# A change to a kernel

A Trainium2 kernel in Tile. Each change is traced through the code before it is run; then its result is given, and at the end why.

## The inputs

From the reference program:

~~~python
D_MODEL = 1024
BATCH = 1
SEQ = 256
DEPTH = 2
GRID_W = 64
CTX_LEN = 256
HEAD_DIM = 64
A_HEADS = 6
A_KV_HEADS = 2
WINDOW = 128
B_HEADS = 4
NA_ROWS = 8
NA_COLS = 16
C_HEADS = 6
C_KV_HEADS = 2
MIX_WIDTH = (A_HEADS + B_HEADS + C_HEADS) * HEAD_DIM
Q_BLOCK = 128
ROPE_BASE = 10000.0
N_EXPERTS = 16
N_EXPERT_GROUPS = 4
TOP_K = 2
D_EXPERT = 512
EXPERT_BLOCK = 512
N_MOD = 6
LN_EPS = 1e-6
QK_EPS = 1e-6
NEG_INF = -1e30
DEEPNORM_ALPHA = (2 * DEPTH) ** 0.25
DEEPNORM_BETA = (8 * DEPTH) ** -0.25
PROJ_SIZES = (A_HEADS * HEAD_DIM, A_KV_HEADS * HEAD_DIM, A_KV_HEADS * HEAD_DIM,
              B_HEADS * HEAD_DIM, B_HEADS * HEAD_DIM, B_HEADS * HEAD_DIM,
              C_HEADS * HEAD_DIM, C_KV_HEADS * HEAD_DIM, C_KV_HEADS * HEAD_DIM)
PROJ_WIDTH = sum(PROJ_SIZES)
VALUE_SLOTS = (2, 5, 8)
kernel_name = 'hybrid_dit_parallel_heads_grouped_moe'
_drawn_inputs = setup_inputs
def setup_inputs(seed: int = 0) -> dict:
    key = jax.random.key(seed)
    ks = jax.random.split(key, 21)
    nrm = jax.random.normal
    f32 = jnp.float32
    col_scale = np.concatenate([np.full((s,), DEEPNORM_BETA if i in VALUE_SLOTS else 1.0, np.float32)
                                for i, s in enumerate(PROJ_SIZES)])
    return {
        'x': nrm(ks[0], (BATCH, SEQ, D_MODEL), f32),
        'c': nrm(ks[1], (BATCH, D_MODEL), f32),
        'ctx': nrm(ks[2], (BATCH, CTX_LEN, D_MODEL), f32),
        'c_ctx': nrm(ks[3], (D_MODEL,), f32),
        'w_in': nrm(ks[4], (DEPTH, D_MODEL, PROJ_WIDTH), f32) * (D_MODEL ** -0.5) * jnp.asarray(col_scale),
        'w_out': nrm(ks[5], (DEPTH, MIX_WIDTH, D_MODEL), f32) * (MIX_WIDTH ** -0.5 * DEEPNORM_BETA),
        'sink': 0.5 * nrm(ks[6], (DEPTH, A_HEADS), f32),
        'rpb': 0.1 * nrm(ks[7], (DEPTH, B_HEADS, 2 * NA_ROWS - 1, 2 * NA_COLS - 1), f32),
        'q_gain': 1.0 + 0.05 * nrm(ks[8], (DEPTH, HEAD_DIM), f32),
        'k_gain': 1.0 + 0.05 * nrm(ks[9], (DEPTH, HEAD_DIM), f32),
        'w_ada': nrm(ks[10], (DEPTH, D_MODEL, N_MOD * D_MODEL), f32) * (0.1 * D_MODEL ** -0.5),
        'b_ada': 0.01 * nrm(ks[11], (DEPTH, N_MOD * D_MODEL), f32),
        'ln1_g': 1.0 + 0.05 * nrm(ks[12], (DEPTH, D_MODEL), f32),
        'ln1_b': 0.01 * nrm(ks[13], (DEPTH, D_MODEL), f32),
        'ln2_g': 1.0 + 0.05 * nrm(ks[14], (DEPTH, D_MODEL), f32),
        'ln2_b': 0.01 * nrm(ks[15], (DEPTH, D_MODEL), f32),
        'w_router': nrm(ks[16], (D_MODEL, N_EXPERTS), f32) * (D_MODEL ** -0.5),
        'router_bias': 0.01 * nrm(ks[17], (N_EXPERTS,), f32),
        'w1': nrm(ks[18], (DEPTH, N_EXPERTS, D_MODEL, D_EXPERT), f32) * (D_MODEL ** -0.5),
        'w3': nrm(ks[19], (DEPTH, N_EXPERTS, D_MODEL, D_EXPERT), f32) * (D_MODEL ** -0.5),
        'w2': nrm(ks[20], (DEPTH, N_EXPERTS, D_EXPERT, D_MODEL), f32) * (D_EXPERT ** -0.5 * DEEPNORM_BETA),
    }
def setup_inputs(seed=0):
    import zlib
    import numpy as np
    out = dict(_drawn_inputs(seed))
    spreads = {}
    factors = {'sink': 38.277, 'rpb': 22.873, 'q_gain': 8.0, 'k_gain': 5.395}
    for name, (base, spread) in spreads.items():
        noise = np.random.default_rng([zlib.crc32(name.encode()), seed]).standard_normal(out[name].shape)
        drawn = base * np.exp(spread * noise) if base else spread * noise
        out[name] = jnp.asarray(drawn.astype(out[name].dtype))
    for name, factor in factors.items():
        out[name] = (out[name] * factor).astype(out[name].dtype)
    return out
~~~

## The kernel

This version passes the check below. Parts that the changes do not touch are left out, as marked.

~~~python
from contextlib import ExitStack
import numpy as np
import concourse.bass as bass
import concourse.tile as tile
from concourse import mybir
from concourse._compat import with_exitstack
F32 = mybir.dt.float32
F32R = mybir.dt.float32r
BF16 = mybir.dt.bfloat16
I32 = mybir.dt.int32
U32 = mybir.dt.uint32
AF = mybir.ActivationFunctionType
ALU = mybir.AluOpType
AX = mybir.AxisListType
PSUM = bass.MemoryType.PSUM
DRAM = bass.MemoryType.DRAM
P = 128
D = 1024
KT = 8
L = 2
NT_LAT = 2
GRID_W = 64
N_TOK = 512
HD = 64
NE = 16
DE = 512
CAP = (112, 64)
ALPHA = float((2 * L) ** 0.25)
EPS = 1e-6
NEG = -1e30
RPB_W = 127
BIG_TOK = 16384.0
RING_A = 3
ADA_EARLY = 2
RING_U = 4
RING_B = 3
DEPTH = 4
PACE = 8
A_ORDER = (0, 3, 1, 4, 2, 5)
CONSTS = {}
_off = 0
for _n, _w in (("ident", 128), ("bmask", 64), ("sel", 2), ("cosx", 128), ("sinx", 128), ("iota", 128),               ("ig", 4), ("ie", 16), ("aux", 4), ("tri", 128), ("maskA", 256), ("ones", 128)):
    if _n == "tri":
        N_KEEP = _off
    CONSTS[_n] = (_off, _w)
    _off += _w
N_CONST = _off
def const_blob():
    c = np.zeros((P, N_CONST), np.float32)
    def put(name, a):
        o, w = CONSTS[name]
        c[:, o:o + w] = a
# ... lines 53 to 56 left out
    m1 = np.where(i[None, :] >= i[:, None], 0.0, NEG)
# ... lines 58 to 68 left out
    put("ones", 1.0)
    put("aux", i[:, None] + P * np.arange(4)[None, :] - BIG_TOK)
    put("sel", (i[:, None] % 32 == np.arange(2)[None, :]).astype(np.float32))
    put("ig", np.arange(4))
# ... lines 73 to 75 left out
def layers(ctx: ExitStack, tc: tile.TileContext, x_in, x_ctx, c_in, w_in, w_out, w_ada, rows_in, lnv, sink, gains, rpbp,
           w_router, rbias, w1, w3, w2, consts, ln2c, bcol_in, out, dbg=None):
    nc = tc.nc
    V, S, G, T = nc.vector, nc.scalar, nc.gpsimd, nc.tensor
    def dump(name, ap):
        if dbg is not None and name in dbg:
            nc.sync.dma_start(dbg[name], ap)
    cpool = ctx.enter_context(tc.tile_pool(name="const", bufs=1))
    xpool = ctx.enter_context(tc.tile_pool(name="xs", bufs=1))
    ring = ctx.enter_context(tc.tile_pool(name="ring", bufs=RING_A))
    ringu = ctx.enter_context(tc.tile_pool(name="ringu", bufs=RING_U))
    wsp = ctx.enter_context(tc.tile_pool(name="wsp", bufs=3))
    sm = ctx.enter_context(tc.tile_pool(name="sm", bufs=6))
    dpool = ctx.enter_context(tc.tile_pool(name="dram", bufs=1, space=DRAM))
    cst = cpool.tile([P, N_KEEP], F32, name="cst")
    cT = cpool.tile([P, KT, 2], F32, name="cT")
    S.dma_start(cT, c_in)
    xs = xpool.tile([P, 4, D], F32, name="xs")
    nc.sync.dma_start(cst, consts[:, :N_KEEP])
    def cc(name):
        o, w = CONSTS[name]
        return cst[:, o:o + w]
# ... lines 98 to 100 left out
    cbf = cpool.tile([P, P + N_CONST - N_KEEP], BF16, name="cbf")
    G.tensor_copy(cbf[:, :P], ident)
    c2 = ringu.tile([P, 2048], F32, tag="wu", name="c2")[:, :N_CONST - N_KEEP]
    S.dma_start(c2, consts[:, N_KEEP:])
    G.tensor_copy(cbf[:, P:], c2)
    def cb(name):
        o, w = CONSTS[name]
        return cbf[:, P + o - N_KEEP:P + o - N_KEEP + w]
    identb = cbf[:, :P]
    identr = cpool.tile([P, P], F32R, name="identr")
# ... lines 111 to 113 left out
    sinkb = cpool.tile([P, L * 6], F32, name="sinkb")
    G.dma_start(sinkb, sink.partition_broadcast(P))
    nsink = cpool.tile([P, L * 6], F32, name="nsink")
    G.tensor_scalar(out=nsink, in0=sinkb, scalar1=-1.0, scalar2=None, op0=ALU.mult)
    gainb = cpool.tile([P, L, 4, HD], F32, name="gainb")
    G.dma_start(gainb.rearrange("p l f d -> p (l f d)"), gains.partition_broadcast(P))
    rbb = cpool.tile([P, NE], F32, name="rbb")
    G.dma_start(rbb, rbias.partition_broadcast(P))
    wr = cpool.tile([P, KT, NE], F32, name="wr")
    G.dma_start(wr, w_router)
    epsc = cpool.tile([P, 1], F32, name="epsc")
    V.memset(epsc, EPS)
    csil = cpool.tile([P, KT, 32], F32, name="csil")
    V.memset(csil, 0.0)
    S.activation(out=csil[:, :, 0:2], in_=cT, func=AF.Silu)
    lncol = cpool.tile([P, 2, KT], F32, name="lncol")
    G.dma_start(lncol, ln2c)
    zeros = cpool.tile([P, 128], F32, name="zeros")
    V.memset(zeros, 0.0)
    def zero_rows(a):
        n = a.shape[0] * a.shape[1] // (P * 128)
        return S.dma_start(a.rearrange("(p a) (b c) -> p (a b) c", p=P, c=128),
                           zeros[:, None, :].to_broadcast([P, n, 128]))
    def unit(src, pool=ring, tag="w"):
        t = pool.tile([P, 2048], F32, tag=tag, name="w")
        keep["unit"] = nc.sync.dma_start(t, src)
        return t
    def split_w(w, n=1024):
        h = wsp.tile([P, n], F32R, tag="wh", name="wh")
        lo = wsp.tile([P, n], F32R, tag="wl", name="wl")
        S.copy(h, w)
        V.tensor_tensor(out=lo, in0=w, in1=h.bitcast(F32), op=ALU.subtract)
        return h, lo
    def mm3(out_, ah, al, bh, bl, start, stop):
        T.matmul(out_, ah, bh, start=start, stop=False)
        T.matmul(out_, ah, bl, start=False, stop=False)
        T.matmul(out_, al, bh, start=False, stop=stop)
    def rsqrt(v, n):
        yi = sm.tile([P, n], I32, tag="rs_i", bufs=2, name="yi")
        V.tensor_scalar(out=yi, in0=v.bitcast(I32), scalar1=1, scalar2=None, op0=ALU.logical_shift_right)
        y = sm.tile([P, n], F32, tag="rs_y", bufs=2, name="y")
        V.tensor_scalar(out=y.bitcast(I32), in0=yi, scalar1=-1.0, scalar2=float(0x5F3759DF), op0=ALU.mult,
                        op1=ALU.add)
        for _ in range(3):
            a = sm.tile([P, n], F32, tag="rs_a", bufs=2, name="a")
            V.tensor_tensor(out=a, in0=y, in1=y, op=ALU.mult)
            b = sm.tile([P, n], F32, tag="rs_b", bufs=2, name="b")
            V.scalar_tensor_tensor(out=b, in0=a, scalar=-0.5, in1=v, op0=ALU.mult, op1=ALU.mult)
            y2 = sm.tile([P, n], F32, tag="rs_y", bufs=2, name="y2")
# ... lines 163 to 165 left out
    def stats(r):
        st = sm.tile([P, 2, 6], F32, tag="bnst", name="st")
        for j in range(2):
            V.bn_stats(out=st[:, j], in_=r[j])
        mv = sm.tile([P, 2], F32, tag="bnmv", name="mv")
        V.bn_aggr(out=mv, in_=st)
        sd = sm.tile([P, 1], F32, tag="sd", name="sd")
        S.activation(out=sd, in_=mv[:, 1:2], func=AF.Sqrt, bias=epsc)
        ve = sm.tile([P, 1], F32, tag="ve", name="ve")
        V.tensor_scalar(out=ve, in0=mv[:, 1:2], scalar1=EPS, scalar2=None, op0=ALU.add)
        def rstd():
            y = sm.tile([P, 1], F32, tag="ny", name="y")
            V.reciprocal(y, sd)
            a = sm.tile([P, 1], F32, tag="na", name="a")
            V.scalar_tensor_tensor(out=a, in0=y, scalar=y, in1=ve, op0=ALU.mult, op1=ALU.mult)
            V.tensor_scalar(out=a, in0=a, scalar1=-0.5, scalar2=1.5, op0=ALU.mult, op1=ALU.add)
            V.tensor_tensor(out=y, in0=y, in1=a, op=ALU.mult)
            nmr = sm.tile([P, 1], F32, tag="nmr", name="nmr")
            V.scalar_tensor_tensor(out=nmr, in0=mv[:, 0:1], scalar=-1.0, in1=y, op0=ALU.mult, op1=ALU.mult)
            return y, nmr
        return mv[:, 0:1], rstd
    def bcast(pool, src_row, name):
        t = pool.tile([P, D], F32, tag=name, name=name)
        G.dma_start(t.rearrange("p (g c) -> p g c", g=4), src_row)
        return t
    half = [slice(0, 512), slice(512, 1024)]
    toep = dpool.tile([L * 4, GRID_W, 7, GRID_W], F32, name="toep")
    def spread_bias(lh):
        tc.keep_in_program_order(S.dma_start(toep[lh].rearrange("q r k -> r q k"),
                    bass.AP(rpbp.tensor, (lh * 15 + 4) * RPB_W + 63, [[RPB_W, 7], [-1, GRID_W], [1, GRID_W]])))
    modd = [dpool.tile([4, P, 256], F32, name=f"modd{l}") for l in range(L)]
    def mod_row(l, v, r):
        return modd[l][v].rearrange("(g r) c -> r g c", r=32)[r].partition_broadcast(P)
    def ln_row(l, i):
        return lnv[l, i].rearrange("(g c) -> g c", g=4).partition_broadcast(P)
    ucol = [[cpool.tile([P, 2, KT], F32, name=f"ucol{l}{v}") for v in range(2)] for l in range(L)]
    def row_vec(l, v):
        t = adar.tile([P, 256], F32, tag="vec", name="vec")
        tc.keep_in_program_order(
            G.dma_start(t, rows_in[l, v].rearrange("(g c) -> g c", g=4).unsqueeze(1).broadcast_to([4, 32, 256])))
        return t
    def ada(l, v, ps, tag):
        base = row_vec(l, v)
        row = adar.tile([P, 256], F32, tag="row", name="row")
        for u in range(4):
            w = unit(w_ada[l, v, u])
            acc = ps().tile([P, 512], F32, tag=tag, name="ada")
# ... lines 213 to 216 left out
            if u == 0 and v in (1, 2, 4, 5):
                V.scalar_tensor_tensor(out=row, in0=acc[:, 0:256], scalar=1.0, in1=base, op0=ALU.add,
                                       op1=ALU.add)
            else:
                V.tensor_tensor(out=row, in0=acc[:, 0:256], in1=base if u == 0 else row, op=ALU.add)
            if u < 3:
                yield
        if v < 2:
            acc = ps().tile([P, 512], F32, tag=tag, name="adat")
# ... lines 226 to 231 left out
        elif v == 3:
            keep["sh2"] = row
        elif v == 4:
            g2 = adar.tile([P, 256], F32, tag="row2", name="g2", bufs=1)
            V.tensor_tensor(out=g2, in0=row, in1=row_vec(l, 6), op=ALU.mult)
            G.dma_start(modd[l][1], g2)
            b2 = adar.tile([P, 256], F32, tag="row2", name="b2", bufs=1)
            V.tensor_tensor(out=b2, in0=row, in1=row_vec(l, 7), op=ALU.mult)
            V.tensor_tensor(out=b2, in0=b2, in1=keep["sh2"], op=ALU.add)
            G.dma_start(modd[l][2], b2)
        else:
            G.dma_start(modd[l][3], row)
    ysum = [dpool.tile([n * P, D], F32, name=f"ysum{l}") for l, n in enumerate((4, 2))]
    first_units = []
    keep = {}
    adar = ctx.enter_context(tc.tile_pool(name="adar", bufs=2))
    bcol = adar.tile([P, 256], F32, tag="row2", name="bcol", bufs=1)[:, :2 * KT].rearrange("p (v k) -> p v k", v=2)
    S.dma_start(bcol, bcol_in)
    def ada_first(b, ps, tag, place):
        for v in (1, 0):
            w = place(w_ada[0, v, b])
            acc = ps.tile([P, 512], F32, tag=tag, name="ada")
# ... lines 254 to 258 left out
            row = adar.tile([P, 256], F32, tag="row", name="row")
            V.tensor_copy(row, acc[:, 0:256])
            acc = ps.tile([P, 512], F32, tag=tag, name="adat")
# ... lines 262 to 267 left out
    def ada_steps(ps, tag, todo):
        for a, v in todo:
            yield from ada(a, v, ps, tag)
            if (a, v) == (1, 1):
                fold_norm()
            yield
    def all_of(steps):
        for _ in steps:
            pass
    def fold_norm():
        sc, sh = ucol[1]
        t = sm.tile([P, 2, KT], F32, tag="fold", name="fold")
        V.tensor_tensor(out=t, in0=sc, in1=lncol[:, 1][:, None, :].to_broadcast([P, 2, KT]), op=ALU.mult)
        V.tensor_tensor(out=sh, in0=sh, in1=t, op=ALU.add)
        V.tensor_tensor(out=sc, in0=sc, in1=lncol[:, 0][:, None, :].to_broadcast([P, 2, KT]), op=ALU.mult)
    def pre_moe(l, sb, sr):
        last = l == L - 1
        n_out = 2 if last else 4
        n_q = n_out * P
        with ExitStack() as st, ExitStack() as su:
            with ExitStack() as sa:
                now = {}
                more_ada = ada_steps(lambda: now["ps"], "s", [(a, v) for a in range(l, L) for v in (range(2, 6) if a == l else range(ADA_EARLY))])
                ap_ = sa.enter_context(tc.tile_pool(name="attn", bufs=1, side="right"))
                qkt = {}
                vt = ap_.tile([P, 4, 512], F32, name="vt")
                wk = sa.enter_context(tc.tile_pool(name="wk", bufs=2, side="right"))
                att = xs if not last else xs[:, 2:4]
                heads = {"A": 6, "B": 4, "C": 6}
                col0 = {"A": 0, "B": 384, "C": 640}
# ... lines 298 to 305 left out
                def evac(out_, in_):
                    nev[0] += 1
                    if nev[0] % 2:
                        S.copy(out_, in_)
                    else:
                        V.tensor_copy(out_, in_)
                class Bank:
                    def __init__(self, key):
                        self.grp, self.b, self.h0, self.h1 = banks[key]
                        self.nb = 1 if self.b < 2 else 2
                        self.nh = self.h1 - self.h0
                        self.o = None
                        self.nm = sm.tile([P, self.nb, self.nh], F32, tag="nm", name="nm", bufs=3)
                        self.z = sm.tile([P, self.nb, self.nh], F32, tag="z", name="z", bufs=3)
                def scores(ps, bk, h):
                    grp, b, nb = bk.grp, bk.b, bk.nb
                    qk, nq = qkt[grp], heads[grp]
                    kv = h if grp == "B" else h % 2
                    kh, kl = nq + kv, nq + (8 - nq) + kv // 2
                    r = slice(64 * (kv % 2), 64 * (kv % 2) + 64)
                    s = ps.tile([P, 512], F32, tag="s", name="s")
# ... lines 327 to 338 left out
                    mx = sm.tile([P, 2], F32, tag="mx", name="mx")
# ... lines 340 to 347 left out
                    p_ = wk.tile([P, 512], F32, tag="p", name="p", bufs=3)
# ... lines 349 to 353 left out
                def values(ps, po, bk, h, p_):
# ... lines 355 to 357 left out
                    if bk.o is None:
                        bk.o = po.tile([P, 512], F32, tag="o", name="o")
                    tp = ps.tile([P, 512], F32, tag="s", name="ptp")
                    for k in range(4):
                        T.transpose(tp[:, k * P:(k + 1) * P], p_[:, k * P:(k + 1) * P], ident)
                    pt = wk.tile([P, 512], F32, tag="pt", name="pt", bufs=3)
# ... lines 364 to 372 left out
                    if bk.grp == "A":
                        es = sm.tile([P, nb, nh], F32, tag="es", name="es", bufs=2)
# ... lines 375 to 378 left out
                    rz = sm.tile([P, nb, nh], F32, tag="rz", name="rz", bufs=2)
# ... lines 380 to 385 left out
                def drain(ps, po, keep_n):
                    while len(pend) > keep_n:
                        values(ps, po, *pend.pop(0))
                def blocks(keys, depth):
                    for key in keys:
                        if key in banks:
                            bk = Bank(key)
                            for h in range(bk.h0, bk.h1):
                                pend.append((bk, h, scores(now["ps"], bk, h)))
                                drain(now["ps"], now["po"], depth)
                                yield
                wq = sa.enter_context(tc.tile_pool(name="wq", bufs=2, side="right"))
                u_hl = [[ringu.tile([P, 2048], F32, tag="wu", name="u").bitcast(F32R).rearrange("p (k c) -> p k c", k=KT)
                         for _ in range(2)] for r in range(2)]
                with ExitStack() as sp:
                    ctab = sp.enter_context(tc.tile_pool(name="ctab", bufs=1, side="right")).tile(
                        [P, 2, 4, HD], F32, name="ctab")
                    wp = sp.enter_context(tc.tile_pool(name="wp", bufs=2, side="right"))
                    pp = sp.enter_context(tc.tile_pool(name="pp", bufs=4, space=PSUM))
                    ps = sp.enter_context(tc.tile_pool(name="ps", bufs=3, space=PSUM))
                    po = sp.enter_context(tc.tile_pool(name="po", bufs=1, space=PSUM))
                    if l == 0:
                        early = [ap_.tile([P, 5120], F32, tag=tag, name="early") for tag in ("qkAB", "qkC")]
                        early = [t[:, u * 2048:u * 2048 + 2048] for t in early for u in range(2)]
                        def place(src):
                            if not early:
                                return unit(src)
                            t = early.pop(0)
                            nc.sync.dma_start(t, src)
                            return t
# ... lines 416 to 420 left out
                    def modulate(k2):
                        for r in range(2):
# ... lines 423 to 425 left out
                            tp = ps.tile([P, 512], F32, tag="s", name="xtp")
# ... lines 427 to 431 left out
                            uf = wp.tile([P, 512], F32, tag="wa", name="uf")
# ... lines 433 to 446 left out
                    def rope(src, t, h0, h1, ca, sn):
                        n = h1 - h0
                        sh = src[:, h0 * HD:h1 * HD]
                        t1 = wp.tile([P, 512], F32, tag="wa", name="t1")
                        t2 = wp.tile([P, 512], F32, tag="wb", name="t2")
# ... lines 452 to 460 left out
                    def finish(grp, t, src, lo, rs=None):
# ... lines 462 to 464 left out
                        if grp not in qkt:
                            qkt[grp] = ap_.tile([P, 10, N_TOK], F32R, tag="qkC" if grp == "C" else "qkAB",
# ... lines 467 to 485 left out
                        hl = wq.tile([P, 1280], F32R, tag="hl", name="hl")
# ... lines 487 to 500 left out
                        while a < n:
                            m = min(4, n - a)
                            tp = now["ps"].tile([P, 512], F32R, tag="s", name="qtp")
# ... lines 504 to 509 left out
                    def project(grp):
                        lo = lows[grp]
                        acc = [pp.tile([P, 512], F32, tag="pp", name=f"pj{t}") for t in range(4)]
# ... lines 513 to 531 left out
                        for t in range(4):
                            c = wq.tile([P, 512], F32, tag="wc", name="pc", bufs=4)
# ... lines 534 to 536 left out
                        if grp == "C":
                            ss = sm.tile([P, 4, 8], F32, tag="ss", name="ss", bufs=1)
                            if last:
                                V.memset(ss, 1.0)
                            for t in range(4):
                                sq = wp.tile([P, 512], F32, tag="wb", name="sq")
# ... lines 543 to 552 left out
                    def tidy():
                        if todo:
                            finish(*todo.pop(0))
# ... lines 556 to 583 left out
                with ExitStack() as sp:
                    wk2 = sp.enter_context(tc.tile_pool(name="wk2", bufs=1, side="right"))
                    ps = sp.enter_context(tc.tile_pool(name="ps_b", bufs=6, space=PSUM))
                    po = sp.enter_context(tc.tile_pool(name="po_b", bufs=2, space=PSUM))
                    o_hl = [ringu.tile([P, 2048], F32, tag="wu", name="o").bitcast(F32R).rearrange(
                        "p (x k c) -> p x k c", x=2, k=KT) for _ in range(n_out)]
                    bt = wk2.tile([P, 2, 4, 256], F32, name="bias")
# ... lines 591 to 612 left out
                    for t in range(n_out):
                        for a in range(0, KT, 4):
                            tp = ps.tile([P, 512], F32, tag="s", name="otp")
# ... lines 616 to 624 left out
                    if l > 0:
                        lg, lb = [wk2.tile([P, D], F32, name=f"lnb{i}") for i in range(2)]
# ... lines 627 to 631 left out
            rt = sr.enter_context(tc.tile_pool(name="rt", bufs=1, side="right"))
            bcp = st.enter_context(tc.tile_pool(name="bc", bufs=1, side="right"))
            tmp = st.enter_context(tc.tile_pool(name="tmp", bufs=2, side="right"))
            wos = su.enter_context(tc.tile_pool(name="wos", bufs=1))
            u2d = dpool.tile([n_out * P, D], F32, name=f"u2d{l}")
            aff = sm.tile([P, n_out, NE], F32, tag="aff", bufs=1, name="aff")
            mods = {}
            def load_mods(r):
                mods[r] = [bcast(bcp, mod_row(l, v, r), f"mod{v}") for v in range(3)]
# ... lines 641 to 644 left out
            pp = st.enter_context(tc.tile_pool(name="po", bufs=4, space=PSUM))
            pt2 = st.enter_context(tc.tile_pool(name="po2", bufs=2, space=PSUM))
            lgt = st.enter_context(tc.tile_pool(name="po3", bufs=1, space=PSUM)).tile([P, 512], F32, name="lgt")
            whl = []
            def w_half(kt):
                if kt % 2 == 0:
                    whl.append(unit(w_out[l, kt // 2]))
                w = whl[kt // 2][:, kt % 2 * 1024:kt % 2 * 1024 + 1024]
                if kt < 3:
                    return split_w(w)
                h = wos.tile([P, 1024], F32R, name=f"h{kt}")
                lo = wos.tile([P, 1024], F32R, name=f"l{kt}")
                S.copy(h, w)
                V.tensor_tensor(out=lo, in0=w, in1=h.bitcast(F32), op=ALU.subtract)
                return h, lo
            def product(t, n, kt, acc):
                wh, wl = ws[kt]
                mm3(acc, o_hl[t][:, 0, kt], o_hl[t][:, 1, kt], wh[:, half[n]], wl[:, half[n]],
                    start=(kt == 0), stop=(kt == 7))
            def residual(t, n, z, acc):
                V.tensor_tensor(out=z[:, half[n]], in0=acc, in1=mods[t // 2][0][:, half[n]], op=ALU.mult)
                V.scalar_tensor_tensor(out=z[:, half[n]], in0=xs[:, t, half[n]], scalar=ALPHA, in1=z[:, half[n]],
                                       op0=ALU.mult, op1=ALU.add)
            def post_norm(t, z):
                _, gg, bb = mods[t // 2]
                mean, rstd = stats([z[:, h] for h in half])
                u2 = tmp.tile([P, D], F32, tag="u2", name="u2")
# ... lines 672 to 685 left out
            def router(t, u2):
                for hf in range(2):
                    tp = pt2.tile([P, 512], F32, tag="tp", name="u2p")
# ... lines 689 to 691 left out
                    ut = tmp.tile([P, 512], F32, tag="u2t", name="ut")
# ... lines 693 to 699 left out
            for t in range(n_out):
                acc = [pp.tile([P, 512], F32, tag="acc", name="oacc") for n in range(2)]
                z = tmp.tile([P, D], F32, tag="z", name="z")
# ... lines 703 to 716 left out
                if t == n_out - 1:
                    su.close()
                    ringb = sb.enter_context(tc.tile_pool(name="ringb", bufs=RING_B))
# ... lines 720 to 724 left out
    def route(l, aff, nt, mp, ps):
        cap = CAP[l]
        sh = [P, nt, NE]
        tt = lambda nm, shape=sh, dt=F32: mp.tile(shape, dt, name=nm)
        sel = tt("sel")
        gs, g2 = tt("gs", [P, nt, 8]), tt("g2", [P, nt, 4])
        G.memset(gs, 4 * NEG)
        V.tensor_tensor(out=sel, in0=aff, in1=rbb[:, None, :].to_broadcast(sh), op=ALU.add)
        s4 = sel.rearrange("p t (g e) -> p (t g) e", e=4)
        hi, lo = tt("hi", [P, nt * 4, 2]), tt("lo", [P, nt * 4, 2])
        V.tensor_tensor(out=hi, in0=s4[:, :, 0::2], in1=s4[:, :, 1::2], op=ALU.max)
        V.tensor_tensor(out=lo, in0=s4[:, :, 0::2], in1=s4[:, :, 1::2], op=ALU.min)
        g2f = g2.rearrange("p t g -> p (t g)")
        h1 = tt("h1", [P, nt * 4])
        V.tensor_tensor(out=h1, in0=hi[:, :, 0], in1=hi[:, :, 1], op=ALU.min)
        V.tensor_tensor(out=g2f, in0=lo[:, :, 0], in1=lo[:, :, 1], op=ALU.max)
        V.tensor_tensor(out=hi[:, :, 0], in0=hi[:, :, 0], in1=hi[:, :, 1], op=ALU.max)
        V.tensor_tensor(out=g2f, in0=g2f, in1=h1, op=ALU.max)
        V.tensor_tensor(out=gs[:, :, 0:4], in0=hi[:, :, 0].rearrange("p (t g) -> p t g", g=4), in1=g2, op=ALU.add)
        def top(src, key):
            m8, i8 = tt(f"m8{key}", [P, nt, 8]), tt(f"i8{key}", [P, nt, 8], U32)
            for t in range(nt):
                V.max(out=m8[:, t], in_=src[:, t])
            for t in range(nt):
                V.max_index(out=i8[:, t], in_max=m8[:, t], in_values=src[:, t])
            f8 = tt(f"f8{key}", [P, nt, 2])
            V.tensor_copy(f8, i8[:, :, 0:2])
            return f8
        gi = top(gs, "g")
        off = tt("off", [P, nt, 4])
        V.tensor_tensor(out=off, in0=cc("ig")[:, None, :].to_broadcast([P, nt, 4]),
                        in1=gi[:, :, 0:1].to_broadcast([P, nt, 4]), op=ALU.not_equal)
        V.scalar_tensor_tensor(out=s4, in0=off.rearrange("p t g -> p (t g)").unsqueeze(2).to_broadcast([P, nt * 4, 4]),
                               scalar=NEG, in1=s4, op0=ALU.mult, op1=ALU.add)
        ei = top(sel, "e")
        ohs = []
        for k in range(2):
            oh = tt(f"oh{k}")
            V.tensor_tensor(out=oh, in0=cc("ie")[:, None, :].to_broadcast(sh), in1=ei[:, :, k:k + 1].to_broadcast(sh),
                            op=ALU.is_equal)
            ohs.append(oh)
        aux = tt("auxg", [P, nt, NE, 2])
        G.tensor_copy(aux[:, :, :, 0], cc("aux")[:, :nt].unsqueeze(2).to_broadcast(sh))
        ohb = tt("ohb", sh, BF16)
        V.tensor_tensor(out=ohb, in0=ohs[0], in1=ohs[1], op=ALU.add)
        pp = ps.tile([P, 512], F32, tag="ix", name="posp")
        for t in range(nt):
            for t0 in range(t + 1):
                T.matmul(pp[:, t * NE:(t + 1) * NE], trib if t0 == t else onesb, ohb[:, t0], start=(t0 == 0),
                         stop=(t0 == t))
        for t in range(nt):
            T.matmul(pp[:, 128:128 + NE], onesb, ohb[:, t], start=(t == 0), stop=(t == nt - 1))
        chosen, gsum = tt("chosen"), tt("gsum", [P, nt])
        V.tensor_tensor(out=chosen, in0=aff, in1=ohb, op=ALU.mult)
        V.reduce_sum(out=gsum, in_=chosen, axis=AX.X)
        V.reciprocal(gsum, gsum)
        V.tensor_tensor(out=aux[:, :, :, 1], in0=chosen, in1=gsum.unsqueeze(2).to_broadcast(sh), op=ALU.mult)
        posm = tt("posm")
        V.tensor_scalar(out=posm, in0=ohb, scalar1=-1.0, scalar2=4096.0, op0=ALU.add, op1=ALU.mult)
        V.tensor_tensor(out=posm, in0=posm, in1=pp[:, 0:nt * NE].rearrange("p (t e) -> p t e", e=NE), op=ALU.add)
# ... lines 785 to 788 left out
        V.reduce_max(out=most, in_=counts, axis=AX.X)
        V.tensor_copy(most_i, most)
        return posm, aux, counts, most_i
    class Experts:
        def __init__(self, l, nt, u2d, m1, m2, ps1, ps2):
            self.m1 = m1
            self.l, self.nt, self.cap, self.u2d = l, nt, CAP[l], u2d
            self.m2, self.ps1, self.ps2 = m2, ps1, ps2
        def tokens(self, pm, ax):
            nt, cap, m1 = self.nt, self.cap, self.m1
            oh = m1.tile([P, nt, cap], F32, tag="oh", name="oh")
            V.tensor_tensor(out=oh, in0=cc("iota")[:, None, :cap].to_broadcast([P, nt, cap]),
                              in1=pm.unsqueeze(2).to_broadcast([P, nt, cap]), op=ALU.is_equal)
            ix = self.ps1.tile([P, 512], F32, tag="ix", name="ix")
            for t in range(nt):
                T.matmul(ix[:cap, 0:2], oh[:, t], ax[:, t], start=(t == 0), stop=(t == nt - 1))
            ii = sm.tile([P, 1], I32, tag="ixi", name="ii")
            V.tensor_scalar(out=ii[:cap], in0=ix[:cap, 0:1], scalar1=BIG_TOK, scalar2=None, op0=ALU.add)
            gs = sm.tile([P, 1], F32, tag="gs", name="gs")
            V.tensor_copy(gs[:cap], ix[:cap, 1:2])
            xg = m1.tile([P, D], F32, tag="xg", name="xg")
            G.memset(xg[:cap], 0.0)
            keep["gather"] = G.indirect_dma_start(xg[:cap], None, self.u2d, bass.IndirectOffsetOnAxis(ap=ii[:cap], axis=0),
                                 bounds_check=nt * P - 1, oob_is_err=False)
            return xg, gs, ii, oh
        def transposed(self, src, n, tag):
            kk, cap, pool = n // P, self.cap, self.m1 if tag == "x" else self.m2
            h = pool.tile([P, kk, P], F32R, tag=tag + "h", name="h")
            lo = pool.tile([P, kk, P], F32R, tag=tag + "l", name="lo")
            for a in range(0, kk, 4):
                tp = self.ps2.tile([P, 512], F32, tag="tp", name="tp")
                for k in range(4):
                    T.transpose(tp[:, k * P:k * P + cap], src[:cap, (a + k) * P:(a + k + 1) * P], ident[:cap, :cap])
                tv = tp.rearrange("p (k c) -> p k c", k=4)[:, :, :cap]
                S.copy(h[:, a:a + 4, :cap], tv)
                V.tensor_tensor(out=lo[:, a:a + 4, :cap], in0=tv, in1=h[:, a:a + 4, :cap].bitcast(F32),
                                op=ALU.subtract)
            return h, lo
        def up(self, m, x, piece):
            cap = self.cap
            xh, xl = x
            a = self.ps1.tile([P, 512], F32, tag=f"h{m}", name="hacc")
            for u in range(2):
                for q in range(2):
                    wh, wl = split_w(piece(2 * u + q))
                    for k in range(2):
                        kt = u * 4 + q * 2 + k
                        mm3(a[:cap], xh[:, kt, :cap], xl[:, kt, :cap], wh[:, k * 512:(k + 1) * 512],
                            wl[:, k * 512:(k + 1) * 512], start=(kt == 0), stop=(kt == 7))
            if m == 1:
                return a
            hs = self.m2.tile([P, DE], F32, tag="hs", name="hs")
            S.activation(out=hs[:cap], in_=a[:cap], func=AF.Silu)
            return hs
        def gated(self, hs, a):
            V.tensor_tensor(out=hs[:self.cap], in0=hs[:self.cap], in1=a[:self.cap], op=ALU.mult)
            return hs
        def result(self, hs, piece):
            cap = self.cap
            hh, hlo = self.transposed(hs, DE, "g")
            acc = [self.ps1.tile([P, 512], F32, tag=f"y{n}", name="yacc") for n in range(2)]
            for k in range(4):
                wh, wl = split_w(piece(k))
                for n in range(2):
                    mm3(acc[n][:cap], hh[:, k, :cap], hlo[:, k, :cap], wh[:, half[n]], wl[:, half[n]],
                        start=(k == 0), stop=(k == 3))
            return acc
        def add(self, acc, gs, ii, dst):
            cap = self.cap
            y = self.m2.tile([P, D], F32, tag="y", name="y")
            for n in range(2):
                S.mul(y[:cap, half[n]], acc[n][:cap], gs[:cap])
            G.indirect_dma_start(dst, bass.IndirectOffsetOnAxis(ap=ii[:cap], axis=0), y[:cap], None,
                                 bounds_check=self.nt * P - 1, oob_is_err=False, compute_op=ALU.add)
    def moe(l, ringb, rt, u2d, aff, nt, sb, ahead):
        cap = CAP[l]
        with ExitStack() as st:
            mp = st.enter_context(tc.tile_pool(name="moe", bufs=1, side="right"))
            m1 = st.enter_context(tc.tile_pool(name="moe1", bufs=2))
            m2 = st.enter_context(tc.tile_pool(name="moe2", bufs=2))
            ps1 = st.enter_context(tc.tile_pool(name="ps1", bufs=1, space=PSUM))
            ps2 = st.enter_context(tc.tile_pool(name="ps2", bufs=2, space=PSUM))
            posm, aux, counts, most = route(l, aff, nt, rt, ps1)
            ex = Experts(l, nt, u2d, m1, m2, ps1, ps2)
            nun, recent = [0], []
            def eunit(src):
                i = nun[0]
                nun[0] += 1
                j = i % (RING_A + RING_U + RING_B)
                pool = (ring, "w") if j < RING_A else (ringu, "wu") if j < RING_A + RING_U else (ringb, "wb")
                t = pool[0].tile([P, 2048], F32, tag=pool[1], name="w")
                d = nc.sync.dma_start(t, src)
                recent.append(d)
                if i == 10:
                    order(d, first_gather, mybir.DependencyClass.Sync)
                if i >= 10:
                    order(d, recent[i - DEPTH], mybir.DependencyClass.Sync)
                if PACE <= i < 10:
                    order(d, keep["u2 written"], mybir.DependencyClass.NoSync)
                return t
            def order(a, b, kind):
                tc.add_manual_dep(a.ins, b.ins.name, mybir.DependencyInfo(kind, mybir.DependencyReason.DATA),
                                  reason="order")
            def load(w, e):
                us = early.pop(0) if early else [eunit(w[l, e, u]) for u in range(2)]
                return lambda i: us[i // 2][:, i % 2 * 1024:i % 2 * 1024 + 1024]
            early = [[eunit(w[l, e, u]) for u in range(2)] for w, e in ((w1, 0), (w3, 0), (w1, 1), (w2, 0), (w3, 1))]
            with tc.If(nc.values_load(most[0:1, 0:1], min_val=0, max_val=nt * P) > cap):
                rnd = m2.tile([P, NE], F32, name="rnd", bufs=1)
                rounds = m2.tile([P, NE], I32, name="rounds", bufs=1)
# ... lines 899 to 902 left out
                                           op1=ALU.add)
                V.tensor_copy(rounds, rnd)
                with tc.For_i(0, NE, 1) as e:
                    def load_e(w):
                        def piece(i):
                            t = m2.tile([P, 1024], F32, tag="wo", name="wo", bufs=1)
                            src = w[l, bass.ds(e, 1), i // 2].rearrange("o p c -> (o p) c")
                            nc.sync.dma_start(t, src[:, i % 2 * 1024:i % 2 * 1024 + 1024])
                            return t
                        return piece
                    pc = m2.tile([P, nt], F32, tag="pc", name="pc", bufs=1)
                    V.tensor_copy(pc, posm[:, :, bass.ds(e, 1)].rearrange("p t o -> p (t o)"))
                    axe = m2.tile([P, nt, 2], F32, tag="axe", name="axe", bufs=1)
                    V.tensor_copy(axe, aux[:, :, bass.ds(e, 1)].rearrange("p t o c -> p t (o c)"))
                    n = nc.values_load(rounds[0:1, bass.ds(e, 1)], min_val=0, max_val=n_max)
                    with tc.For_i(0, n, 1):
                        V.tensor_scalar(out=pc, in0=pc, scalar1=-float(cap), scalar2=None, op0=ALU.add)
                        xg, gs, ii, _ = ex.tokens(pc, axe)
                        x = ex.transposed(xg, D, "x")
                        hs = ex.gated(ex.up(0, x, load_e(w1)), ex.up(1, x, load_e(w3)))
                        ex.add(ex.result(hs, load_e(w2)), gs, ii, ysum[l])
            with tc.high_priority():
                toks = [ex.tokens(posm[:, :, e], aux[:, :, e]) for e in range(2)]
            first_gather = keep["gather"]
            x = ex.transposed(toks[0][0], D, "x")
            hs = ex.up(0, x, load(w1, 0))
            for e in range(NE):
                xn = ex.transposed(toks[e + 1][0], D, "x") if e + 1 < NE else None
                hs = ex.gated(hs, ex.up(1, x, load(w3, e)))
                if e + 2 < NE:
                    toks.append(ex.tokens(posm[:, :, e + 2], aux[:, :, e + 2]))
                if e == 2:
                    rows_ = [mod_row(l, 3, r) for r in range(nt // 2)]
                    if l == L - 1:
                        rows_ += [ln_row(l, 2), ln_row(l, 3)]
                    bcs = [mp.tile([P, D], F32, name=f"bcm{i}") for i in range(len(rows_))]
                    for tl, r in zip(bcs, rows_):
                        order(G.dma_start(tl.rearrange("p (g c) -> p g c", g=4), r), keep["gather"],
                              mybir.DependencyClass.NoSync)
                if e == NE - 1:
                    break
                hn = ex.up(0, xn, load(w1, e + 1))
                ex.add(ex.result(hs, load(w2, e)), *toks[e][1:3], ysum[l])
                x, hs = xn, hn
            oht = m2.tile([P, nt, P], F32R, tag="oht", name="oht", bufs=1)
            tp = ps2.tile([P, 512], F32, tag="tp", name="tp")
            for t in range(nt):
                T.transpose(tp[:cap, t * P:(t + 1) * P], toks[-1][3][:, t], ident)
            V.tensor_copy(oht[:cap].rearrange("p t c -> p (t c)"), tp[:cap, :nt * P])
            yu = [ringb.tile([P, 2048], F32, tag="wb", name="yu") for _ in range(nt // 2)]
            ys = [yu[t // 2][:, t % 2 * D:t % 2 * D + D] for t in range(nt)]
            piece = load(w2, NE - 1)
            for u in range(nt // 2):
                keep["sums"] = nc.sync.dma_start(yu[u].rearrange("p (t c) -> p t c", t=2), ysum[l].rearrange("(u t p) c -> u p t c", t=2, p=P)[u])
            acc = ex.result(hs, piece)
            ahead(order)
            with tc.high_priority():
                for t in range(nt):
                    eng = V if t < nt // 2 else G
                    eng.tensor_tensor(out=ys[t], in0=ys[t], in1=bcs[t // 2], op=ALU.mult)
                    eng.tensor_tensor(out=xs[:, t], in0=xs[:, t], in1=ys[t], op=ALU.add)
            yl, yl2 = [], [ringb.tile([P, 2048], F32, tag="wb", name="yl") for _ in range(2)]
            yt = m2.tile([P, D], F32, tag="y", name="yt")
            for r in range(nt // 2):
                yl.append([y2[:, r * D:r * D + D].bitcast(F32R) for y2 in yl2])
                for n in range(2):
                    hh, lo = [y[:cap, half[n]] for y in yl[r]]
                    V.scalar_tensor_tensor(out=yt[:cap, half[n]], in0=acc[n][:cap], scalar=toks[-1][1][:cap],
                                           in1=bcs[r][:cap, half[n]], op0=ALU.mult, op1=ALU.mult)
                    S.copy(hh, yt[:cap, half[n]])
                    V.tensor_tensor(out=lo, in0=yt[:cap, half[n]], in1=hh.bitcast(F32), op=ALU.subtract)
            for t in range(nt):
                pool, tags = ((ps1, ("h0", "h1")), (ps2, ("tp", "tp")), (ps1, ("y0", "y1")))[t % 3]
                acc = [pool.tile([P, 512], F32, tag=tag, name="racc") for tag in tags]
# ... lines 977 to 981 left out
                if l < L - 1:
                    y, nmr = rstd()
                    for n in range(2):
                        S.activation(out=xs[:, t, half[n]], in_=acc[n], func=AF.Identity, scale=y, bias=nmr)
                else:
                    z = ys[t]
                    for n in range(2):
                        V.scalar_tensor_tensor(out=z[:, half[n]], in0=acc[n], scalar=mean, in1=bcs[-2][:, half[n]],
                                               op0=ALU.subtract, op1=ALU.mult)
                    y, _ = rstd()
                    for n in range(2):
                        V.scalar_tensor_tensor(out=z[:, half[n]], in0=z[:, half[n]], scalar=y, in1=bcs[-1][:, half[n]],
                                               op0=ALU.mult, op1=ALU.add)
                        (nc.sync if n else nc.scalar).dma_start(out[t * P:(t + 1) * P, half[n]], z[:, half[n]])
            dump(f"x2_{l}", xs)
    for l in range(L):
        with ExitStack() as sb, ExitStack() as sr:
            ringb, rt, u2d, aff = pre_moe(l, sb, sr)
            def ahead(order):
                if l == 0:
                    for u in range(RING_A):
                        first_units.append(unit(w_in[1, u]))
                        order(keep["unit"], keep["sums"], mybir.DependencyClass.NoSync)
            moe(l, ringb, rt, u2d, aff, 2 if l == L - 1 else 4, sb, ahead)
def arrange(inp):
    f = lambda n: np.asarray(inp[n])
    deint = np.concatenate([np.arange(0, HD, 2), np.arange(1, HD, 2)])
    swap = np.concatenate([np.arange(1, HD, 2), np.arange(0, HD, 2)])
# ... lines 1010 to 1048 left out
    up = lambda a: cont(a.reshape(L, NE, 2, 4, P, DE).swapaxes(3, 4)).reshape(L, NE, 2, P, 2048)
# ... lines 1050 to 1054 left out
ORDER = ["x", "ctx", "c", "w_in", "w_out", "w_ada", "rows", "lnv", "sink", "gains", "rpb", "w_router", "router_bias",
         "w1", "w3", "w2", "consts", "ln2c", "bcol"]
def kernel(**inputs):
# ... lines 1058 to 1062 left out
    for name in ORDER:
        a = np.ascontiguousarray(arr[name])
        feeds[f"in_{name}_dram"] = a
        args.append(nc.dram_tensor(f"in_{name}_dram", a.shape, mybir.dt.from_np(a.dtype), kind="ExternalInput").ap())
    args.append(nc.dram_tensor("out_0_dram", (256, D), F32, kind="ExternalOutput").ap())
# ... lines 1068 to 1072 left out
~~~

## The check

Each version is built for the chip and then run in the instruction-level simulator with its race detector on. The run must end, and the outputs must be finite and agree with the reference within bounds. A version can fail by a data race, a semaphore race, a deadlock, NaN or inf, wrong values, a read of memory that it has not written, or a refusal by the build. The simulator fills memory that was never written with NaN and refuses most reads of bytes that still belong to an earlier tile. Tile gives a tile its slot at its first write; tiles of one tag take their slots in the order in which the code first writes them, while other ready work may be reordered; a deadlock over slots is found when the kernel is built. The race detector takes semaphore waits and drains, with what follows from them, as order. Queue order serves between TensorE's matmuls and transposes, except in the row-tile case below; on another engine it does not order a compute instruction's write after an earlier compute instruction's read, whatever the distance. It also counts as data races, when nothing orders them, two engines on one PSUM bank and 32-partition quadrant, reads included; two matmuls from different row tiles of one tiling mode into one bank and quadrant; and two Pool instructions in which different Q7 cores both read or both write the same 16 partitions, the cores being counted from each operand's start partition. A wait on an engine's compute instruction covers its earlier compute instructions. Most reads of SBUF or PSUM bytes last written under another tensor's name are refused, padding included.

## Change 1, to the kernel above

~~~diff
--- before.py
+++ after.py
@@ -134,15 +134,21 @@
         n = a.shape[0] * a.shape[1] // (P * 128)
         return S.dma_start(a.rearrange("(p a) (b c) -> p (a b) c", p=P, c=128),
                            zeros[:, None, :].to_broadcast([P, n, 128]))
+    keep = {}
     def unit(src, pool=ring, tag="w"):
         t = pool.tile([P, 2048], F32, tag=tag, name="w")
         keep["unit"] = nc.sync.dma_start(t, src)
         return t
-    def split_w(w, n=1024):
-        h = wsp.tile([P, n], F32R, tag="wh", name="wh")
-        lo = wsp.tile([P, n], F32R, tag="wl", name="wl")
+    def order(a, b, kind):
+        tc.add_manual_dep(a.ins, b.ins.name, mybir.DependencyInfo(kind, mybir.DependencyReason.DATA), reason="order")
+    def split_w(w, n=1024, eng=V, pair=None):
+        if isinstance(w, tuple):
+            return w
+        h, lo = pair or [wsp.tile([P, n], F32R, tag=tag, name=tag) for tag in ("wh", "wl")]
         S.copy(h, w)
-        V.tensor_tensor(out=lo, in0=w, in1=h.bitcast(F32), op=ALU.subtract)
+        d = eng.tensor_tensor(out=lo, in0=w, in1=h.bitcast(F32), op=ALU.subtract)
+        if "index" in keep:
+            order(d, keep["index"], mybir.DependencyClass.NoSync)
         return h, lo
     def mm3(out_, ah, al, bh, bl, start, stop):
         T.matmul(out_, ah, bh, start=start, stop=False)
@@ -243,7 +249,6 @@
             G.dma_start(modd[l][3], row)
     ysum = [dpool.tile([n * P, D], F32, name=f"ysum{l}") for l, n in enumerate((4, 2))]
     first_units = []
-    keep = {}
     adar = ctx.enter_context(tc.tile_pool(name="adar", bufs=2))
     bcol = adar.tile([P, 256], F32, tag="row2", name="bcol", bufs=1)[:, :2 * KT].rearrange("p (v k) -> p v k", v=2)
     S.dma_start(bcol, bcol_in)
@@ -803,14 +808,14 @@
             for t in range(nt):
                 T.matmul(ix[:cap, 0:2], oh[:, t], ax[:, t], start=(t == 0), stop=(t == nt - 1))
             ii = sm.tile([P, 1], I32, tag="ixi", name="ii")
-            V.tensor_scalar(out=ii[:cap], in0=ix[:cap, 0:1], scalar1=BIG_TOK, scalar2=None, op0=ALU.add)
+            found = V.tensor_scalar(out=ii[:cap], in0=ix[:cap, 0:1], scalar1=BIG_TOK, scalar2=None, op0=ALU.add)
             gs = sm.tile([P, 1], F32, tag="gs", name="gs")
             V.tensor_copy(gs[:cap], ix[:cap, 1:2])
             xg = m1.tile([P, D], F32, tag="xg", name="xg")
             G.memset(xg[:cap], 0.0)
             keep["gather"] = G.indirect_dma_start(xg[:cap], None, self.u2d, bass.IndirectOffsetOnAxis(ap=ii[:cap], axis=0),
                                  bounds_check=nt * P - 1, oob_is_err=False)
-            return xg, gs, ii, oh
+            return xg, gs, ii, oh, found
         def transposed(self, src, n, tag):
             kk, cap, pool = n // P, self.cap, self.m1 if tag == "x" else self.m2
             h = pool.tile([P, kk, P], F32R, tag=tag + "h", name="h")
@@ -824,13 +829,13 @@
                 V.tensor_tensor(out=lo[:, a:a + 4, :cap], in0=tv, in1=h[:, a:a + 4, :cap].bitcast(F32),
                                 op=ALU.subtract)
             return h, lo
-        def up(self, m, x, piece):
+        def up(self, m, x, pieces):
             cap = self.cap
             xh, xl = x
             a = self.ps1.tile([P, 512], F32, tag=f"h{m}", name="hacc")
             for u in range(2):
                 for q in range(2):
-                    wh, wl = split_w(piece(2 * u + q))
+                    wh, wl = split_w(pieces[2 * u + q])
                     for k in range(2):
                         kt = u * 4 + q * 2 + k
                         mm3(a[:cap], xh[:, kt, :cap], xl[:, kt, :cap], wh[:, k * 512:(k + 1) * 512],
@@ -843,12 +848,12 @@
         def gated(self, hs, a):
             V.tensor_tensor(out=hs[:self.cap], in0=hs[:self.cap], in1=a[:self.cap], op=ALU.mult)
             return hs
-        def result(self, hs, piece):
+        def result(self, hs, pieces):
             cap = self.cap
             hh, hlo = self.transposed(hs, DE, "g")
             acc = [self.ps1.tile([P, 512], F32, tag=f"y{n}", name="yacc") for n in range(2)]
             for k in range(4):
-                wh, wl = split_w(piece(k))
+                wh, wl = split_w(pieces[k])
                 for n in range(2):
                     mm3(acc[n][:cap], hh[:, k, :cap], hlo[:, k, :cap], wh[:, half[n]], wl[:, half[n]],
                         start=(k == 0), stop=(k == 3))
@@ -886,13 +891,15 @@
                 if PACE <= i < 10:
                     order(d, keep["u2 written"], mybir.DependencyClass.NoSync)
                 return t
-            def order(a, b, kind):
-                tc.add_manual_dep(a.ins, b.ins.name, mybir.DependencyInfo(kind, mybir.DependencyReason.DATA),
-                                  reason="order")
             def load(w, e):
-                us = early.pop(0) if early else [eunit(w[l, e, u]) for u in range(2)]
-                return lambda i: us[i // 2][:, i % 2 * 1024:i % 2 * 1024 + 1024]
-            early = [[eunit(w[l, e, u]) for u in range(2)] for w, e in ((w1, 0), (w3, 0), (w1, 1), (w2, 0), (w3, 1))]
+                if early:
+                    return early.pop(0)
+                us = [eunit(w[l, e, u]) for u in range(2)]
+                return [us[i // 2][:, i % 2 * 1024:i % 2 * 1024 + 1024] for i in range(4)]
+            early = []
+            early = [load(w, e) for w, e in ((w1, 0), (w3, 0), (w1, 1), (w2, 0), (w3, 1))]
+            for i in range(2):
+                early[0][i] = split_w(early[0][i], eng=G)
             with tc.If(nc.values_load(most[0:1, 0:1], min_val=0, max_val=nt * P) > cap):
                 rnd = m2.tile([P, NE], F32, name="rnd", bufs=1)
                 rounds = m2.tile([P, NE], I32, name="rounds", bufs=1)
@@ -903,13 +910,15 @@
                                            op1=ALU.add)
                 V.tensor_copy(rounds, rnd)
                 with tc.For_i(0, NE, 1) as e:
-                    def load_e(w):
-                        def piece(i):
-                            t = m2.tile([P, 1024], F32, tag="wo", name="wo", bufs=1)
-                            src = w[l, bass.ds(e, 1), i // 2].rearrange("o p c -> (o p) c")
+                    class Quarters:
+                        def __init__(self, w):
+                            self.w = w
+                        def __getitem__(self, i):
+                            t = m2.tile([P, D], F32, tag="y", name="wo")
+                            src = self.w[l, bass.ds(e, 1), i // 2].rearrange("o p c -> (o p) c")
                             nc.sync.dma_start(t, src[:, i % 2 * 1024:i % 2 * 1024 + 1024])
-                            return t
-                        return piece
+                            return split_w(t, pair=[m1.tile([P, D], F32, tag="xg", name="wos").bitcast(F32R)
+                                                    for _ in range(2)])
                     pc = m2.tile([P, nt], F32, tag="pc", name="pc", bufs=1)
                     V.tensor_copy(pc, posm[:, :, bass.ds(e, 1)].rearrange("p t o -> p (t o)"))
                     axe = m2.tile([P, nt, 2], F32, tag="axe", name="axe", bufs=1)
@@ -917,15 +926,17 @@
                     n = nc.values_load(rounds[0:1, bass.ds(e, 1)], min_val=0, max_val=n_max)
                     with tc.For_i(0, n, 1):
                         V.tensor_scalar(out=pc, in0=pc, scalar1=-float(cap), scalar2=None, op0=ALU.add)
-                        xg, gs, ii, _ = ex.tokens(pc, axe)
+                        xg, gs, ii = ex.tokens(pc, axe)[:3]
                         x = ex.transposed(xg, D, "x")
-                        hs = ex.gated(ex.up(0, x, load_e(w1)), ex.up(1, x, load_e(w3)))
-                        ex.add(ex.result(hs, load_e(w2)), gs, ii, ysum[l])
+                        hs = ex.gated(ex.up(0, x, Quarters(w1)), ex.up(1, x, Quarters(w3)))
+                        ex.add(ex.result(hs, Quarters(w2)), gs, ii, ysum[l])
             with tc.high_priority():
                 toks = [ex.tokens(posm[:, :, e], aux[:, :, e]) for e in range(2)]
             first_gather = keep["gather"]
+            keep["index"] = toks[-1][4]
             x = ex.transposed(toks[0][0], D, "x")
             hs = ex.up(0, x, load(w1, 0))
+            del keep["index"]
             for e in range(NE):
                 xn = ex.transposed(toks[e + 1][0], D, "x") if e + 1 < NE else None
                 hs = ex.gated(hs, ex.up(1, x, load(w3, e)))
~~~

### Trace

1. The diff, hunk by hunk.
 - `keep = {}` moves above `unit`; `order` becomes a function of `layers`; `split_w` gains a tuple pass-through, `eng`, `pair`, and a NoSync edge to `keep["index"]`. Tags `wh`, `wl` (3 slots each).
 - The later `keep = {}` goes.
 - `tokens` also returns `found`, the Vector instruction that writes `ii`.
 - `up` and `result` index `pieces[...]` instead of calling `piece(...)`.
 - The `order` of `moe` goes, `load` returns a list of four slices, `early` is built through `load`, and `early[0][0]`, `early[0][1]` are split on GpSimd before `tc.If`.
 - In the overflow loop `Quarters` loads into m2 tag `y` (2 slots) and splits into two m1 tiles of tag `xg` (2 slots); tag `wo` goes.
 - `keep["index"]` is set before `ex.up(0, x, load(w1, 0))` and deleted after it.

2. Names. Does anything use `keep` before it exists, or lose an entry? The first user is `unit`, below the new line; the old line is gone, so nothing resets it. `order` inside `eunit` now resolves to the function in `layers`, with the same body, and `ahead(order)` receives it. `load` tests `early` while `early` is being built: `early = []` stands first, so each of the five calls falls through to `eunit`, and i runs 0..9 as before. `first_gather` is touched only at i == 10, reached at `load(w1, 2)`, after its assignment.

3. Which weights does each product receive? The list is w1/0, w3/0, w1/1, w2/0, w3/1. The calls are `load(w1, 0)`, then at e=0 `load(w3, 0)`, `load(w1, 1)`, `load(w2, 0)`, then at e=1 `load(w3, 1)`; after that `early` is empty and e=1 loads w1/2 fresh. Slice i is `us[i // 2]` at column 0 or 1024, the old formula: i=0,1 from u=0, i=2,3 from u=1. At e=15 `load(w2, 15)` feeds `ex.result(hs, piece)`, which now indexes a list. The old lambda survives nowhere in the printed callers.

4. Tuples. `split_w` ends in `return h, lo`, a tuple, and `early[0]` is a list, so assignment into it is legal. In `up`, `pieces[0]` is a tuple and returns at once; `pieces[2]` is a slice and is split. `Quarters.__getitem__` also returns a tuple, so nothing is split twice. Its closure reads `e` and `l` when called, inside the loop, where `e` is the register index. That agrees with the old `piece`.

5. The GpSimd subtract: `in0=w` F32 in SBUF, `in1=h.bitcast(F32)` in SBUF, `out=lo` F32R in SBUF. Is PSUM touched? No. Arithmetic is fp32 elementwise, and the Trainium skill's GPSIMD Engine Reference lists an elementwise two-input operation there as slower but legal, each core working on its own 16 partitions. All three operands start at partition 0 and cover 128, so no two cores share partitions. The skill does not say anything against float32r as a Pool output; the bytes are 4 wide. The operand is acceptable as far as the printed facts go.

6. Order around that subtract. `lo` needs `h` from ScalarE and `w` from DMA: both are tracked tile dependencies across engines, so waits are emitted. TensorE later reads `wl` last written by Pool, again tracked. Ring slot reuse after Pool's read is carried by the tile release, which depends on all accessors. No access escapes tracking.

7. Slots of `wh` and `wl`. Before `moe`, `w_half` holds three pairs (kt 0, 1, 2) until the last `product`. Can the early split block on them? Its first write comes after those products in code, and they do not need it; the slots drain. Then pieces 0 and 1 take two of three slots and stay live across `tc.If`. Would the If need three? Inside it the only split passes `pair=`, so `wh` and `wl` are not touched there. Afterwards piece 2 takes the third slot, piece 3 waits for piece 0's six matmuls, which depend only on `x` and pieces already split. The queue moves on.

8. Slots inside the loop. First trip: `tokens` writes `xg` in slot a (memset, gather). Piece 0: `S.copy` writes `h` in slot b, the subtract writes `lo`, which needs slot a; slot a is released after the eight transposes of `x = ex.transposed(xg, D, "x")`, which use tags `xh` and `xl`, not `xg`. No circle. Piece 1: `h` and `lo` wait for the matmuls that read slots a and b; all belong to piece 0. A middle one, the first piece of w3, waits only for the last of w1. Last: w2 piece 3, whose matmuls need `hh`, `hlo` (tags `gh`, `gl`) and tags `y0`, `y1`. Total `xg` allocations per trip 1 + 12·2 = 25. An odd count could matter only if slots rotated at run time; they are fixed addresses and the back edge is a full barrier.

9. Tag `y` in the loop: 12 loads plus one in `add`, two slots. Each load is released by its own copy and subtract, so `add` finds a slot after w2 pieces 2 and 3 have been split. The indirect DMA reads `y[:cap]`, written by `S.mul` over both halves. Do stale bytes get read? `wos` tiles are written in all 128 partitions and 1024 columns before the matmuls; `xg[:cap]` is memset under its own name before the transpose reads `src[:cap]`. Nothing unwritten is read.

10. Bitcast `xg` tiles: `S.copy(h, w)` writes through F32R, and the subtract also writes F32R, so matmul operands are rounded producers. Both names stay the same tile. Shapes: `wh[:, half[n]]` and `wh[:, k * 512:(k + 1) * 512]` fit in 1024.

11. The NoSync edge. When does `"index" in keep` hold? Only during `ex.up(0, x, load(w1, 0))`; pieces 0 and 1 return before `d`, pieces 2 and 3 give two Vector subtracts ordered behind `found` of `toks[1]`. `found` depends on `oh` and the `ix` matmuls, with tag `ix` freed by the reads of `toks[0]`; none of these needs pieces 2 or 3. Both ends are on VectorE and share no bytes, so no wait is lost. After `del`, layer 1 starts clean, and its early splits and Quarters precede the new assignment. No cycle forms.

12. Tuple width: `ex.tokens(pc, axe)[:3]` gives xg, gs, ii; `toks[e][1:3]` is gs, ii; `toks[-1][3]` is still `oh`. Space: tag `wo` (4 KiB) is dropped, the others keep their sizes, so usage falls.

13. Weighing. No fault was found. The riskiest new access is the reuse of both `xg` slots for weight halves inside the loop; it closes because `ex.transposed(xg, D, "x")` finishes reading before the second slot is required, and the releases cover every reader. Some doubt remains over the float32r Pool output and over how the builder handles tiles held across `tc.If`. The forecast is that the version passes.

Verdict before the run: it passes the check (chance of passing: 86 in 100).

### Result

The version passed the check.

## Why change 1 passed

A near version deadlocked:

~~~text
DeadlockException: Deadlock detected!
Tile w_3980 (needed by I-3981, InstDMACopy from kernel.py::886) is waiting for a slot of tag 'wu' of pool 'ringu' (bufs=4); all of that tag's slots are held by w_3314, w_3316, w_3318, w_3320.
Tile wh_3437 (needed by I-3350, BassTileConditionalBlock from kernel.py::904) is waiting for a slot of tag 'wh' (without tag= or offset=, a tile's tag is its name) of pool 'wsp' (bufs=3); only 2 of that tag's slots are held (by wh_3328, wh_3332), but this control-flow block can't start until as many are free as its body uses.
If the tiles on a line above must be live at the same time, raise bufs= for their tag or give some of them another tag.
[cut]
~~~

From that version to this one:

~~~diff
--- before.py
+++ after.py
@@ -142,9 +142,8 @@
     def order(a, b, kind):
         tc.add_manual_dep(a.ins, b.ins.name, mybir.DependencyInfo(kind, mybir.DependencyReason.DATA), reason="order")
-    def split_w(w, n=1024, eng=V):
+    def split_w(w, n=1024, eng=V, pair=None):
         if isinstance(w, tuple):
             return w
-        h = wsp.tile([P, n], F32R, tag="wh", name="wh")
-        lo = wsp.tile([P, n], F32R, tag="wl", name="wl")
+        h, lo = pair or [wsp.tile([P, n], F32R, tag=tag, name=tag) for tag in ("wh", "wl")]
         S.copy(h, w)
         d = eng.tensor_tensor(out=lo, in0=w, in1=h.bitcast(F32), op=ALU.subtract)
@@ -916,8 +915,9 @@
                             self.w = w
                         def __getitem__(self, i):
-                            t = m2.tile([P, 1024], F32, tag="wo", name="wo", bufs=1)
+                            t = m2.tile([P, D], F32, tag="y", name="wo")
                             src = self.w[l, bass.ds(e, 1), i // 2].rearrange("o p c -> (o p) c")
                             nc.sync.dma_start(t, src[:, i % 2 * 1024:i % 2 * 1024 + 1024])
-                            return t
+                            return split_w(t, pair=[m1.tile([P, D], F32, tag="xg", name="wos").bitcast(F32R)
+                                                    for _ in range(2)])
                     pc = m2.tile([P, nt], F32, tag="pc", name="pc", bufs=1)
                     V.tensor_copy(pc, posm[:, :, bass.ds(e, 1)].rearrange("p t o -> p (t o)"))
~~~

The easiest place to break is `tc.If`, entered while the pairs made by `early[0][i] = split_w(early[0][i], eng=G)` are held. They are freed only by matmuls of `ex.up(0, x, load(w1, 0))`, written after the block.

The message gives the deciding rule: a control-flow block cannot start until as many slots of a tag are free as its body uses. In the near version each `Quarters` piece came back unsplit, so `up` and `result` split it into tags `wh` and `wl` inside the block. With `wh_3328` and `wh_3332` held, one of three `wh` slots was free and `BassTileConditionalBlock` waited for more. That the holders' readers could not run ahead of the block is likely; the message does not trace that side. The DMA waiting on `wu` is likely a consequence.

Here `return split_w(t, pair=[m1.tile([P, D], F32, tag="xg", name="wos").bitcast(F32R)` puts the halves in `xg`, and the tuple then passes through, so the body uses no `wh` or `wl`. The tags that the body uses for its pieces instead, `xg` and `y`, have no printed earlier user in these pools: the outer `toks` are written after the block, so their slots are free at entry. The kernel before the change split inside the block too, but nothing printed held a pair from before the block to after it.

The trace in hindsight. The forecast was right. Step 7 decided it: it asked whether the If needs three slots and closed that with `pair=`, the line that the near version lacks. It did not state the block-entry rule, and no step tested `xg` and `y` against it; steps 8 and 9 only followed their slots inside the body.

Step 13 is false in "before the second slot is required": the second `xg` slot is free at once for piece 0's `h`. It is `lo`, the third tile of the tag, that needs the eight transposes done, as step 8 says.

The pass settles both doubts of step 13 for the builder and simulator: the float32r output on Pool, and tiles held across `tc.If`. Neither was run on a chip.

To carry over. When a change makes tiles before a conditional block that are read only after it, check each tag in which the block's body first writes tiles: as the message puts it, the block can't start until as many slots are free as its body uses.
